# A change to a kernel

A Trainium2 kernel in raw Bass. Each change is traced through the code before it is run; then its result is given, and at the end why.

## The inputs

From the reference program:

~~~python
D_MODEL = 1024
BATCH = 1
SEQ = 512
DEPTH = 1
CHUNK = 64
D_MIX = D_MODEL
D_GMLP = D_MIX // 2
GMLP_GROUPS = 4
GMLP_GROUP_DIM = D_GMLP // GMLP_GROUPS
GMLP_BLOCK = 128
D_SB = D_MIX - D_GMLP
SB_HEADS = 8
SB_HEAD_DIM = D_SB // SB_HEADS
SB_QBLOCK = 128
N_EXPERTS = 64
TOP_K = 8
N_GROUPS = 8
TOPK_GROUPS = 4
D_EXPERT = D_MODEL // 4
D_SHARED = D_EXPERT
ROUTED_SCALE = 2.5
EPS = 1e-6
D_IN = 2 * D_GMLP + 3 * D_SB
kernel_name = 'hybrid_gmlp_stickbreak_moe_block'
_drawn_inputs = setup_inputs
def setup_inputs(seed: int = 0) -> dict:
    key = jax.random.key(seed)
    ks = jax.random.split(key, 24)
    n = lambda k, shape, s: jax.random.normal(k, shape, jnp.float32) * s
    L, D, E, F = DEPTH, D_MODEL, N_EXPERTS, D_EXPERT
    return {
        'x': n(ks[0], (BATCH, SEQ, D), 1.0),
        'c': n(ks[1], (BATCH, D), 1.0),
        'w_ada': n(ks[2], (L, D, 6 * D), 0.5 * D ** -0.5),
        'b_ada': n(ks[3], (L, 6 * D), 0.02),
        'g_pre_mix': 1.0 + n(ks[4], (L, D), 0.02),
        'w_in': n(ks[5], (L, D, D_IN), D ** -0.5),
        'ln_sgu_g': 1.0 + n(ks[6], (L, D_GMLP), 0.02),
        'ln_sgu_b': n(ks[7], (L, D_GMLP), 0.02),
        'w_spatial': n(ks[8], (L, GMLP_GROUPS, GMLP_BLOCK, GMLP_BLOCK), GMLP_BLOCK ** -0.5),
        'b_spatial': 1.0 + n(ks[9], (L, GMLP_GROUPS, GMLP_BLOCK), 0.1),
        'g_branch': 1.0 + n(ks[10], (L, D_MIX), 0.02),
        'w_out': n(ks[11], (L, D_MIX, D), D_MIX ** -0.5),
        'g_post_mix': 1.0 + n(ks[12], (L, D), 0.02),
        'g_pre_ffn': 1.0 + n(ks[13], (L, D), 0.02),
        'w_router': n(ks[14], (L, D, E), D ** -0.5),
        'router_bias': n(ks[15], (L, E), 0.01),
        'w_gate': n(ks[16], (L, E, D, F), D ** -0.5),
        'w_up': n(ks[17], (L, E, D, F), D ** -0.5),
        'w_down': n(ks[18], (L, E, F, D), F ** -0.5),
        'ws_gate': n(ks[19], (L, D, D_SHARED), D ** -0.5),
        'ws_up': n(ks[20], (L, D, D_SHARED), D ** -0.5),
        'ws_down': n(ks[21], (L, D_SHARED, D), D_SHARED ** -0.5),
        'g_post_ffn': 1.0 + n(ks[22], (L, D), 0.02),
    }
def setup_inputs(seed=0):
    import zlib
    import numpy as np
    out = dict(_drawn_inputs(seed))
    spreads = {}
    factors = {'g_pre_mix': 3.143,
     'ln_sgu_g': 6.824,
     'ln_sgu_b': 7.047,
     'g_branch': 4.027,
     'g_post_mix': 3.784,
     'g_post_ffn': 8.0}
    for name, (base, spread) in spreads.items():
        noise = np.random.default_rng([zlib.crc32(name.encode()), seed]).standard_normal(out[name].shape)
        drawn = base * np.exp(spread * noise) if base else spread * noise
        out[name] = __import__('jax').numpy.asarray(drawn.astype(out[name].dtype))
    for name, factor in factors.items():
        out[name] = (out[name] * factor).astype(out[name].dtype)
    return out
~~~

## The kernel

This version passes the check below. Parts that the changes do not touch are left out, as marked.

~~~python
from contextlib import ExitStack
import concourse.bass as bass
from concourse import mybir
F32 = mybir.dt.float32
F32R = mybir.dt.float32r
BF16 = mybir.dt.bfloat16
I32 = mybir.dt.int32
U32 = mybir.dt.uint32
ALU = mybir.AluOpType
ACT = mybir.ActivationFunctionType
AX_X = mybir.AxisListType.X
P = 128
D = 1024
T = 512
TT = T // P
KD = D // P
KH = KD // 2
DG = 512
GROUPS = 4
HEADS = 8
HD = 64
CHUNK = 64
E = 64
# ... lines 24 to 27 left out
F = 256
KF = F // P
# ... lines 30 to 34 left out
OVER = TOPK * T // P
# ... lines 36 to 39 left out
def block_kernel(nc, x, c, w_ada, b_ada, g_pre_mix, w_in, ln_sgu_g, ln_sgu_b, w_spatial, b_spatial,
                 g_branch, w_out, g_post_mix, g_pre_ffn, w_router, router_bias, w_gate, w_up,
                 w_down, ws_gate, ws_up, ws_down, g_post_ffn, out):
    with ExitStack() as ctx:
        def sem(name):
            return ctx.enter_context(nc.semaphore(name))
        base = 16512
        def at(name, shape, dt, off):
            return nc.alloc_sbuf_tensor_at(name, shape, dt, offset=base + off)
        KB = 1024
# ... lines 50 to 52 left out
        yall = at("yall", [P, TT, 9, D], F32, 0)
        ada = at("ada", [P, 2, 2, D], F32, 0)
        acc = at("acc", [P, 2, D], F32, 16 * KB)
        grow = at("grow", [P, D], F32, 24 * KB)
        lng = at("lng", [P, DG], F32, 28 * KB)
        lnb = at("lnb", [P, DG], F32, 30 * KB)
        h1hi = at("h1hi", [P, KD, T], F32R, 32 * KB)
        h1lo = at("h1lo", [P, KD, T], F32R, 96 * KB)
        wraw = at("wraw", [P, 2, KH, 512], F32, 48 * KB)
# ... lines 62 to 69 stand in the diff
        vv = at("vv", [P, TT, 512], F32, 128 * KB)
# ... lines 71 to 86 stand in the diff
        htlo = at("htlo", [P, KD, P], F32R, 168 * KB)
        ysb = at("ysb", [P, D], F32, 172 * KB)
        b2 = at("b2", [P, D], F32, 176 * KB)
        ga2 = at("ga2", [P, D], F32, 180 * KB)
        junk = at("junk", [P, D], F32, 184 * KB)
# ... lines 92 to 129 left out
        ysh = at("ysh", [P, 2, D], F32, 72 * KB)
# ... lines 131 to 135 left out
        bsh = small("bsh", [P, KD], F32)
        gpm = small("gpm", [P, KD], F32)
# ... lines 138 to 144 stand in the diff
        rs = small("rs", [P, 6, TT], F32)
        nt = small("nt", [P, TT], F32)
# ... lines 147 to 175 left out
        def bank(b, n=1):
            return ps[:, b * BANK:(b + n) * BANK]
        h_rows = nc.dram_tensor("h_rows", [T, D], F32, kind="Internal").ap()
        y_rows = nc.dram_tensor("y_rows", [9 * T, D], F32, kind="Internal").ap()
        c_in = sem("c_in")
        x_in = [sem(f"x_in{t}") for t in range(TT)]
# ... lines 182 to 184 left out
        ada_used = sem("ada_used")
        win_in = [sem(f"win_in{s}") for s in range(2)]
# ... lines 187 to 193 stand in the diff
        const_ok = sem("const_ok")
        pool_step = sem("pool_step")
# ... lines 196 to 203 left out
        z_ok = sem("z_ok")
        acc_ok = sem("acc_ok")
        mod_mm = sem("mod_mm")
        row_ok = sem("row_ok")
# ... lines 208 to 213 left out
        proj_mm = sem("proj_mm")
        proj_ev = sem("proj_ev")
        vmean_ok = sem("vmean_ok")
        vn_ok = sem("vn_ok")
        mixed_mm = sem("mixed_mm")
# ... lines 219 to 224 stand in the diff
        att_ok = sem("att_ok")
        att_tr = sem("att_tr")
# ... lines 227 to 232 stand in the diff
        wo_o = sem("wo_o")
        wo_x = sem("wo_x")
        h2_ok = sem("h2_ok")
# ... lines 236 to 257 left out
        w_in_sem = [[sem(f"w_in{s}{p}") for p in range(3)] for s in range(2)]
# ... lines 259 to 288 left out
        wo_v = w_out.rearrange("(k p) n -> p k n", p=P)
# ... lines 290 to 295 left out
        COLG = [DG, 0, 2 * DG, 2 * DG + 512, 2 * DG + 1024]
        PIECES = 2 * len(COLG)
# ... lines 298 to 302 left out
        AW = {j: T - P * j for j in range(TT)}
        ST_X, ST_VS, ST_V, ST_G, ST_S, ST_O = range(6)
# ... lines 305 to 308 left out
        def pair_out(ac, A, ct):
            ac.wait_ge(o_mm, 2 * ct + 2)
# ... lines 311 to 325 stand in the diff
                    sp.wait_ge(row_ok, 1)
                    sp.dma_start(grow[:, :], g_pre_ffn.partition_broadcast(P)).then_inc(grow_in, 16)
                if n == 21:
                    sp.wait_ge(row_ok, 2)
# ... lines 330 to 338 stand in the diff
            def load(e, slot, sems, before):
                for p_ in range(3):
                    before(p_)
                    load_piece(e, slot, sems, p_)
            def freed(n):
# ... lines 344 to 353 stand in the diff
            sp.wait_ge(lg_mm, 1)
            load_piece(1, 1, w_in_sem[1], 1)
            for t in range(TT):
                sp.wait_ge(sdn_ev, t + 1)
                sp.dma_start(y_rows[8 * T + t * P:8 * T + (t + 1) * P, :], ysh[:, t % 2, :])\
                  .then_inc(ysh_out[t % 2], 16)
            load_piece(1, 1, w_in_sem[1], 2)
            with sp.Fori(1, E // 2) as i:
                for s in range(2):
                    load(i * 2 + s, s, w_in_sem[s], lambda p_: freed(i * 6 + (3 * s - 5 + p_)))
            sp.wait_ge(over_ok, 1)
            n = sp.value_load(nover[0:1, 0:1], min_val=0, max_val=OVER)
            with sp.If(n > 0):
                with sp.Fori(0, n) as j:
                    e = sp.value_load(eid[0:1, bass.ds(j, 1)], min_val=0, max_val=E - 1)
                    load(e, 0, wx_in, lambda p_: freed(j * 3 + (3 * (E - 1) + 1 + p_)))
            sp.wait_ge(scattered, n * 16 + 16 * E)
            for t in range(TT):
                if t == 0:
                    sp.wait_ge(ysh_out[0], 16 * TT // 2)
                    sp.wait_ge(ysh_out[1], 16 * TT // 2)
                sp.dma_start(yall[:, t], y_v[t]).then_inc(y_in[t], 16)
            for t in range(TT):
                sp.wait_ge(out_ok, t + 1)
                sp.dma_start(out[t * P:(t + 1) * P, :], xs[:, t, :]).then_inc(out_done, 16)
            sp.wait_ge(out_done, 16 * TT)
        @block.gpsimd
        def _(gp):
# ... lines 382 to 403 left out
            gp.sem_inc(const_ok, 1)
            for i in range(PIECES + 1):
                if i < PIECES:
# ... lines 407 to 415 left out
                if i >= 1:
                    j = i - 1
                    gp.wait_ge(wphi_ok, j + 1)
                    gp.tensor_tensor(wplo[:, j % 2, KH // 2:], wraw[:, j % 2, KH // 2:],
                                     wphi[:, j % 2, KH // 2:].bitcast(F32), ALU.subtract).then_inc(wplo_pool, 1)
            gp.wait_ge(proj_mm, 4 * PIECES)
            then(gp.memset(restart[:, :], 0.0))
# ... lines 423 to 435 stand in the diff
            for t in range(TT):
                then(gp.iota(vtab[:, t, :, 0], [[0, COLS]], base=t * P, channel_multiplier=0,
# ... lines 438 to 440 left out
            gp.sem_inc(const_ok, 1)
            def gather(b):
                gp.wait_ge(idx_ok, b + 1)
                gp.sem_inc(gather_go, 1)
# ... lines 445 to 447 left out
            def scatter(b):
                gp.wait_ge(y_ok, b + 1)
                gp.wait_ge(idxs_ok, b + 1)
                gp.sem_inc(scatter_go, 1)
# ... lines 452 to 454 left out
            def low_raw(b, wslot, rslot, piece):
                gp.wait_ge(hi_ok, b * 3 + (piece + 1))
                c0 = 2048 - POOL_K * 256
                gp.tensor_tensor(part(wlo, wslot, piece, c0, 2048), raw[:, rslot, piece, c0:2048],
                                 part(whi, wslot, piece, c0, 2048).bitcast(F32), ALU.subtract)\
                  .then_inc(lo_pool, 1)
            def one(b, wslot, rslot, first):
                low_raw(b, wslot, rslot, 0)
                low_raw(b, wslot, rslot, 1)
                gather(b + 1)
# ... lines 465 to 471 stand in the diff
            gp.wait_ge(idx_ok, 1)
            gp.indirect_dma_start(out=hg[:, :, :].rearrange("p k q -> p (k q)"), out_offset=None,
# ... lines 474 to 488 left out
            gp.sem_inc(fill_ok, 1)
# ... lines 490 to 499 left out
        def _(ac):
            A = nc.scalar.activation
# ... lines 502 to 506 left out
            def load(dst, src):
                ac.dma_start(dst, src).then_inc(vec_in, 16)
            load(bsc[:, :], b_ada[SC1 * D:(SC1 + 1) * D].rearrange("(p k) -> p k", k=KD))
            load(bsh[:, :], b_ada[SH1 * D:(SH1 + 1) * D].rearrange("(p k) -> p k", k=KD))
            load(gpm[:, :], g_pre_mix.rearrange("(p k) -> p k", k=KD))
            load(wsp[:, :, :], w_spatial.rearrange("g i j -> i g j"))
            with nc.allow_non_contiguous_dma(reason="two short vectors by column"):
                load(gb[:, :], g_branch.rearrange("(k p) -> p k", p=P))
# ... lines 515 to 517 left out
            load(ga1[:, :], b_ada[GA1 * D:(GA1 + 1) * D].partition_broadcast(P))
            load(a2[:, :], b_ada[SC2 * D:(SC2 + 1) * D].partition_broadcast(P))
            load(b2[:, :], b_ada[SH2 * D:(SH2 + 1) * D].partition_broadcast(P))
            load(ga2[:, :], b_ada[GA2 * D:(GA2 + 1) * D].partition_broadcast(P))
# ... lines 522 to 524 left out
            A(sc_col[:, :], c_col[:, :], ACT.Silu).then_inc(sc_ok, 1)
            roots = [0]
            def take_root(st, c0=0, c1=TT):
                roots[0] += 1
                ac.wait_ge(var_ok, roots[0])
                A(root[:, st, c0:c1], var[:, st, c0:c1], ACT.Sqrt).then_inc(root_ok, 1)
            for t in range(TT):
                ac.wait_ge(x_in[t], 16)
# ... lines 533 to 538 stand in the diff
                    ac.wait_ge(proj_mm, 4 * (i - 1))
                A(wphi[:, i % 2], wraw[:, i % 2], ACT.Copy).then_inc(wphi_ok, 1)
            ac.wait_ge(ab_ok, 1)
            for k in range(KD):
# ... lines 543 to 545 left out
                A(h1f[:, k % 2], bank(H1_BANK[k]), ACT.Identity, bias=b1c[:, k:k + 1], scale=a1c[:, k:k + 1])\
# ... lines 547 to 549 left out
            def evacuate(g):
                for m in range(4):
                    ac.wait_ge(proj_mm, 8 * g + 4 + m + 1)
                    src = bank(m)
                    if g == 0:
                        ins = A(v_sb[:, m, :], src, ACT.Gelu_apprx_tanh, accum_out=stat[:, ST_VS, m:m + 1])
                    elif g == 1:
                        ins = A(u_sb[:, m, :], src, ACT.Gelu_apprx_tanh)
                    elif g == 2:
                        ins = A(qt[:, m, :], src, ACT.Copy, scale=HD ** -0.5)
                    elif g == 3:
                        ins = A(kt[:, m, :], src, ACT.Copy)
                    else:
                        ins = A(vv[:, m, :], src, ACT.Copy)
# ... lines 564 to 570 stand in the diff
            piece_high(3)
            piece_high(4)
            ac.wait_ge(vmean_ok, 1)
            for t in range(TT):
                ins = A(junk[:, 0:DG], v_sb[:, t, :], ACT.Square, accum_out=stat[:, ST_V, t:t + 1])
# ... lines 576 to 589 left out
            for t in range(TT):
                ins = A(junk[:, 0:DG], u_sb[:, t, :], ACT.Square, accum_out=stat[:, ST_G, t:t + 1])
# ... lines 592 to 594 left out
            for h in range(HEADS + 1):
                if h < HEADS:
# ... lines 597 to 599 left out
                    A(beta[:, h % 2], ps[:, 0:1280], ACT.Sigmoid).then_inc(beta_ok, 1)
                    A(rest[:, h % 2], ps[:, 0:1280], ACT.Sigmoid, scale=-1.0).then_inc(beta_ok, 1)
                if h >= 1:
                    g = h - 1
                    ac.wait_ge(att_tr, g + 1)
# ... lines 605 to 610 stand in the diff
            take_root(ST_X)
            def shared_silu(t):
                ac.wait_ge(sgu_mm, t + 1)
                if t >= 1:
                    ac.wait_ge(sact_ok, t)
                A(sg[:, :], bank(SH_BANK[t])[:, 0:F], ACT.Silu).then_inc(ssg_ok, 1)
            def shared_evac(t):
# ... lines 618 to 620 left out
                A(sht[:, t % 2], bank(6)[:, 0:F].rearrange("p (k q) -> p k q", k=KF), ACT.Copy)\
                    .then_inc(sat_ev, 1)
            def shared_rows(t):
# ... lines 624 to 626 left out
                A(ysh[:, t % 2, :], bank(4, 2), ACT.Copy).then_inc(sdn_ev, 1)
            def high(b, wslot, rslot, piece, landed):
                ac.wait_ge(*landed)
                A(part(whi, wslot, piece, 0, 2048), raw[:, rslot, piece, :], ACT.Copy).then_inc(hi_ok, 1)
            for t in range(TT):
                ac.wait_ge(wo_mm, t + 1)
# ... lines 633 to 636 left out
                if t >= 2:
                    ac.wait_ge(h2_ok, t - 1)
                A(o_sb[:, t % 2, :], pa, ACT.Copy, scale=rs[:, ST_G, t:t + 1]).then_inc(wo_a, 1)
                ac.wait_ge(wo_o, t + 1)
                A(junk[:, :], o_sb[:, t % 2, :], ACT.Square, accum_out=stat[:, ST_S, t:t + 1]).then_inc(sumsq, 1)
                take_root(ST_S, t, t + 1)
                ac.wait_ge(wo_x, t + 1)
                A(junk[:, :], xs[:, t, :], ACT.Square, accum_out=stat[:, ST_O, t:t + 1]).then_inc(sumsq, 1)
# ... lines 645 to 655 left out
            high(0, 0, 0, 0, (w_in_sem[0][0], 16))
            shared_rows(0)
            shared_evac(1)
            high(0, 0, 0, 1, (w_in_sem[0][1], 16))
# ... lines 660 to 666 left out
            def silu(b):
                ac.wait_ge(gu_mm, b + 1)
                A(sg[:, :], bank(2)[:, 0:F], ACT.Silu).then_inc(silu_ok, 1)
            def ht_high(b):
                ac.wait_ge(ht_tr, b + 1)
                A(hthi[:, :, :], bank(0, 2).rearrange("p (k q) -> p k q", k=KD), ACT.Copy).then_inc(hthi_ok, 1)
            def y_out(b):
                ac.wait_ge(scattered, b * 16)
                A(ysb[:, :], bank(4, 2), ACT.Copy).then_inc(y_ok, 1)
            def one(b, wslot, rslot, landed, first):
# ... lines 677 to 679 left out
                if first >= 1:
                    if first == 1:
                        ac.wait_ge(gu_mm, b)
                        A(sg[:, :], bank(2)[:, 0:F], ACT.Silu).then_inc(silu_ok, 1)
# ... lines 684 to 693 left out
                if first == 2:
                    A(ysb[:, :], bank(4, 2), ACT.Copy).then_inc(y_ok, 1)
                if first > 2:
                    y_out(b - 2)
            one(0, 0, 0, [(w_in_sem[0][p_], 16) for p_ in range(3)], 0)
            for s in range(2):
                ac.wait_ge(ysh_out[s], 16 * TT // 2)
            one(1, 1, 1, [(w_in_sem[1][p_], 16) for p_ in range(3)], 1)
            one(2, 0, 0, [(w_in_sem[0][p_], 32) for p_ in range(3)], 2)
            one(3, 1, 1, [(w_in_sem[1][p_], 32) for p_ in range(3)], 3)
            with ac.Fori(2, E // 2) as i:
                for s in range(2):
                    one(i * 2 + s, s, s, [(w_in_sem[s][p_], i * 16 + 16) for p_ in range(3)], 3)
# ... lines 707 to 716 left out
            for t in range(TT):
                ac.wait_ge(ysum_ok, t + 1)
                A(junk[:, :], yall[:, t, 0, :], ACT.Square, accum_out=stat[:, ST_S, t:t + 1]).then_inc(sumsq, 1)
                take_root(ST_S, t, t + 1)
        @block.tensor
        def _(pe):
            mm = pe.matmul
# ... lines 724 to 726 left out
            pe.wait_ge(z_ok, TT)
# ... lines 728 to 733 left out
            for ch in range(2):
                pe.wait_ge(acc_ok, ch + 1)
                cols = acc[:, ch, :].rearrange("p (q k) -> p k q", k=KD)
# ... lines 737 to 742 left out
            def modulation_row(ch):
                pe.wait_ge(acc_ok, ch + 1)
                if ch > 2:
                    pe.wait_ge(row_ok, ch - 2)
                for hf in range(2):
                    ins = mm(bank(6 + hf), ones[:, :], acc[:, ch % 2, hf * 512:(hf + 1) * 512],
                             start=True, stop=True)
                ins.then_inc(mod_mm, 1)
            def project(i):
# ... lines 752 to 756 left out
                for m in range(4):
                    if h == 0 and g >= 1:
                        pe.wait_ge(proj_ev, 4 * (g - 1) + m + 1)
                    for k in range(KH):
                        wh, wl = wphi[:, i % 2, k, :], wplo[:, i % 2, k, :]
                        hh, hl = h1hi[:, KH * h + k, :], h1lo[:, KH * h + k, :]
                        for n, (w, x_) in enumerate(((wh, hh), (wl, hh), (wh, hl))):
# ... lines 764 to 767 left out
                            ins = mm(bank(m), st, mv, start=(h == 0 and k == 0 and n == 0),
                                     stop=(h == 1 and k == KH - 1 and n == 2))
                    ins.then_inc(proj_mm, 1)
            def mix(g):
                if g >= 2:
                    pe.wait_ge(og_ok, g - 1)
                mm(bank(4 + g % 2), wspt[:, g, :], v_sb[:, :, g * P:(g + 1) * P], start=True, stop=True)\
# ... lines 775 to 781 stand in the diff
            project(0)
            project(1)
            pe.wait_ge(h1_act, KD)
            pe.wait_ge(vec_in, 16 * 13)
            for g in range(GROUPS):
                ins = transpose(bank(4)[:, g * P:(g + 1) * P], wsp[:, g, :])
# ... lines 788 to 795 left out
            pe.wait_ge(vn_ok, 1)
# ... lines 797 to 807 left out
            gated_tr(2)
            gated_tr(3)
# ... lines 810 to 816 stand in the diff
                if h >= 1:
                    pe.wait_ge(beta_ok, 2 * h)
                for t in (3, 2, 0, 1):
                    mm(ps[:, ZOFF[t]:ZOFF[t] + ZW[t]], qt[r0:r0 + HD, ct, t * P:(t + 1) * P],
                       kt[r0:r0 + HD, ct, 0:ZW[t]], start=(t != 0), stop=True, skip_group_check=True)
                for t in (3, 2, 0, 1):
                    o = ZOFF[t] + P * t
                    ins = mm(ps[:, o:o + P], identb[:, :], negmask[:, :], start=False, stop=True,
# ... lines 825 to 835 left out
                ins.then_inc(att_tr, 1)
            def values_mm(h):
# ... lines 838 to 844 stand in the diff
                             skip_group_check=True)
                ins.then_inc(o_mm, 1)
            def squares_mm(ct):
                pe.wait_ge(o_ev, ct + 1)
                for t in range(TT):
                    ins = mm(ps[:, 7 * BANK + 4 * t + ct:7 * BANK + 4 * t + ct + 1], sq[:, t * P:(t + 1) * P],
                             ones[:, 0:1], start=True, stop=True)
                ins.then_inc(ss_mm, 1)
            for h in range(HEADS + 2):
                if h < HEADS:
# ... lines 855 to 857 left out
                if 1 <= h <= HEADS:
                    weights_tr(h - 1)
                if h >= 4 and h % 2 == 0:
                    squares_mm((h - 4) // 2)
            squares_mm(3)
# ... lines 863 to 869 stand in the diff
                    pe.wait_ge(h2_ev, t - 1)
# ... lines 871 to 878 stand in the diff
                for k in range(KD):
                    ins = transpose(ps[:, (t % 2) * 4 * BANK + k * P:(t % 2) * 4 * BANK + (k + 1) * P],
                                    h2p[:, t % 2, k, :])
                ins.then_inc(h2_tr, 1)
            def router(t):
                pe.wait_ge(h2_ev, t + 1)
                for k in range(KD):
                    ins = mm(ps[:, 2 * BANK + t * E:2 * BANK + (t + 1) * E], h2t[:, k, t * P:(t + 1) * P],
                             wr[:, k, :], start=(k == 0), stop=(k == KD - 1))
                if t == TT - 1:
                    ins.then_inc(lg_mm, 1)
            def shared_up(t):
                if t == 3:
                    pe.wait_ge(sact_ok, 1)
                for k in range(KD):
                    ins = mm(bank(SH_BANK[t]), h2t[:, k, t * P:(t + 1) * P], wsgu[:, :, k, :],
                             start=(k == 0), stop=(k == KD - 1))
                ins.then_inc(sgu_mm, 1)
            def shared_tr(t):
                pe.wait_ge(sact_ok, t + 1)
                if t == 0:
                    pe.wait_ge(h2_ok, TT)
                for k in range(KF):
                    ins = transpose(bank(6)[:, k * P:(k + 1) * P], act_s[:, k, :])
                ins.then_inc(sat_tr, 1)
            def shared_down(t):
# ... lines 905 to 907 left out
                for hf in range(2):
                    for k in range(KF):
                        ins = mm(bank(4 + hf), sht[:, t % 2, k, :], wsd[:, k, hf * 512:(hf + 1) * 512],
# ... lines 911 to 1015 left out
            mm(ps[:, 6 * BANK + 128:6 * BANK + 128 + OVER], ones[0:E, :], jm[:, :], start=True, stop=True)\
# ... lines 1017 to 1027 left out
        def _(v):
# ... lines 1029 to 1036 left out
            def factor(st, width, c0=0, c1=TT, src=None, wait=True):
                if wait:
                    sums[0] += 1
                    v.wait_ge(sumsq, sums[0])
                vv_, rr, r = var[:, st, c0:c1], root[:, st, c0:c1], rs[:, st, c0:c1]
                V.tensor_scalar(vv_, stat[:, st, c0:c1] if src is None else src, 1.0 / width, EPS,
                                ALU.mult, ALU.add).then_inc(var_ok, 1)
                vars_[0] += 1
                v.wait_ge(root_ok, vars_[0])
                then(V.reciprocal(r, rr))
                then(V.tensor_tensor(nt[:, c0:c1], r, r, ALU.mult))
# ... lines 1048 to 1058 stand in the diff
                if q == 0 and ch >= 2:
                    v.wait_ge(mod_mm, ch - 1)
                v.wait_ge(ada_in[n % 2], 16 * (n // 2 + 1))
                for r in range(2):
                    k = 2 * q + r
                    src = ada[:, n % 2, r, :]
                    if k == 0:
                        ins = V.tensor_scalar(acc[:, ch % 2, :], src, sc_col[:, 0:1], None, ALU.mult)
                    else:
                        ins = V.scalar_tensor_tensor(out=acc[:, ch % 2, :], in0=src, scalar=sc_col[:, k:k + 1],
                                                     in1=acc[:, ch % 2, :], op0=ALU.mult, op1=ALU.add)
                    if r == 0:
                        then(ins)
                    else:
                        ins.then_inc(ada_used, 1)
# ... lines 1074 to 1081 stand in the diff
            then(V.scalar_tensor_tensor(out=a1c[:, :], in0=m[:, 0:KD], scalar=1.0, in1=bsc[:, :],
                                        op0=ALU.add, op1=ALU.add))
            then(V.tensor_tensor(a1c[:, :], a1c[:, :], gpm[:, :], ALU.mult))
            V.tensor_tensor(b1c[:, :], m[:, KD:2 * KD], bsh[:, :], ALU.add).then_inc(ab_ok, 1)
            v.wait_ge(ab_ok, 1)
            def piece_low(i):
                v.wait_ge(wphi_ok, i + 1)
                V.tensor_tensor(wplo[:, i % 2, 0:KH // 2], wraw[:, i % 2, 0:KH // 2],
                                wphi[:, i % 2, 0:KH // 2].bitcast(F32), ALU.subtract).then_inc(wplo_dve, 1)
            for k in range(KD):
                v.wait_ge(h1_act, k + 1)
                then(V.tensor_copy(h1hi[:, k, :], h1f[:, k % 2]))
                V.tensor_tensor(h1lo[:, k, :], h1f[:, k % 2], h1hi[:, k, :].bitcast(F32), ALU.subtract)\
# ... lines 1095 to 1097 left out
            def mod_row(ch, dst, gain, plus_one):
                v.wait_ge(mod_mm, ch + 1)
                if plus_one:
                    ins = V.scalar_tensor_tensor(out=dst[:, :], in0=bank(6, 2), scalar=1.0, in1=dst[:, :],
                                                 op0=ALU.add, op1=ALU.add)
                else:
                    ins = V.tensor_tensor(dst[:, :], bank(6, 2), dst[:, :], ALU.add)
                if gain:
                    then(ins)
                    v.wait_ge(grow_in, 16 * gain)
                    ins = V.tensor_tensor(dst[:, :], dst[:, :], grow[:, :], ALU.mult)
                ins.then_inc(row_ok, 1)
            def gate(g):
                v.wait_ge(mixed_mm, g + 1)
                V.scalar_tensor_tensor(out=u_sb[:, :, g * P:(g + 1) * P],
                                       in0=bank(4 + g % 2).rearrange("p (t q) -> p t q", t=TT),
                                       scalar=bsp[:, g:g + 1], in1=u_sb[:, :, g * P:(g + 1) * P],
                                       op0=ALU.add, op1=ALU.mult).then_inc(og_ok, 1)
            piece_low(1)
            for i in range(2, PIECES):
# ... lines 1118 to 1123 left out
                if i == 3:
                    v.wait_ge(proj_ev, 4)
                    then(V.tensor_scalar(nt[:, :], stat[:, ST_VS, :], -1.0 / DG, None, ALU.mult))
# ... lines 1127 to 1130 left out
                    gate(0)
                    gate(1)
# ... lines 1133 to 1138 stand in the diff
                if i == 3:
                    v.wait_ge(wsp_tr, 1)
                    then(V.tensor_copy(wspt[:, :, :], bank(4).rearrange("p (g q) -> p g q", g=GROUPS)))
                    V.memset(wspt[CHUNK:P, :, 0:CHUNK], 0.0).then_inc(wsp_ok, 1)
                if i == 4:
                    factor(ST_V, DG)
                    for t in range(TT):
                        then(V.scalar_tensor_tensor(out=v_sb[:, t, :], in0=v_sb[:, t, :],
                                                    scalar=rs[:, ST_V, t:t + 1], in1=lng[:, :],
# ... lines 1148 to 1156 stand in the diff
                then(V.tensor_tensor_scan(rest[:, h % 2, ::-1], rest[:, h % 2, ::-1], restart[:, ::-1], 1.0,
# ... lines 1158 to 1163 stand in the diff
            factor(ST_X, DG, wait=False)
            v.sem_inc(rs_sb_ok, 1)
            for t in range(TT):
                o = o_sb[:, t % 2, :]
                pb = ps[:, ((t % 2) * 4 + 2) * BANK:((t % 2) * 4 + 4) * BANK]
                v.wait_ge(wo_a, t + 1)
                V.scalar_tensor_tensor(out=o, in0=pb, scalar=rs[:, ST_X, t:t + 1], in1=o,
                                       op0=ALU.mult, op1=ALU.add).then_inc(wo_o, 1)
                factor(ST_S, D, t, t + 1)
                then(V.scalar_tensor_tensor(out=o, in0=o, scalar=rs[:, ST_S, t:t + 1], in1=ga1[:, :],
                                            op0=ALU.mult, op1=ALU.mult))
                V.tensor_tensor(xs[:, t, :], xs[:, t, :], o, ALU.add).then_inc(wo_x, 1)
                factor(ST_O, D, t, t + 1)
                then(V.scalar_tensor_tensor(out=o, in0=xs[:, t, :], scalar=rs[:, ST_O, t:t + 1], in1=a2[:, :],
                                            op0=ALU.mult, op1=ALU.mult))
# ... lines 1179 to 1181 left out
                V.tensor_tensor(h2p[:, t % 2].rearrange("p k q -> p q k"),
                                o.rearrange("p (q k) -> p q k", k=KD),
                                b2[:, :].rearrange("p (q k) -> p q k", k=KD), ALU.add).then_inc(h2_ok, 1)
            def shared_act(t):
# ... lines 1186 to 1188 left out
                V.tensor_tensor(act_s[:, :, :].rearrange("p k q -> p q k"),
                                bank(SH_BANK[t])[:, F:2 * F].rearrange("p (q k) -> p q k", k=KF),
                                sg[:, :].rearrange("p (q k) -> p q k", k=KF), ALU.mult).then_inc(sact_ok, 1)
# ... lines 1192 to 1260 left out
            def over_select():
# ... lines 1262 to 1270 left out
                V.tensor_scalar(jm[:, :], jm[:, :], -float(P), None, ALU.mult).then_inc(selx_ok, 1)
# ... lines 1272 to 1280 left out
            def onehot(b):
                src = vtab[:, :, b, :] if isinstance(b, int) else \
# ... lines 1283 to 1288 left out
            def tables(b):
# ... lines 1290 to 1304 left out
                v.sem_inc(idx_ok, 1)
            def low(b, wslot, rslot, piece):
                v.wait_ge(hi_ok, b * 3 + (piece + 1))
                c1 = 2048 - POOL_K * 256
                V.tensor_tensor(part(wlo, wslot, piece, 0, c1), raw[:, rslot, piece, 0:c1],
                                part(whi, wslot, piece, 0, c1).bitcast(F32), ALU.subtract).then_inc(lo_dve, 1)
            def times_up(b):
                v.wait_ge(silu_ok, b + 1)
                V.scalar_tensor_tensor(out=act_s[:, :, :].rearrange("p k q -> p q k"),
                                       in0=sg[:, :].rearrange("p (q k) -> p q k", k=KF), scalar=col(gater, b),
                                       in1=bank(2)[:, F:2 * F].rearrange("p (q k) -> p q k", k=KF),
                                       op0=ALU.mult, op1=ALU.mult).then_inc(act_ok, 1)
            def ht_low(b):
                v.wait_ge(hthi_ok, b + 1)
                V.tensor_tensor(htlo[:, :, :], bank(0, 2).rearrange("p (k q) -> p k q", k=KD),
                                hthi[:, :, :].bitcast(F32), ALU.subtract).then_inc(htlo_ok, 1)
            def acts_split(b):
                v.wait_ge(at_tr, b + 1)
                src = bank(3)[:, 0:F].rearrange("p (k q) -> p k q", k=KF)
                V.tensor_copy(acthi[:, :, :], src).then_inc(acthi_ok, 1)
                v.wait_ge(acthi_ok, b + 1)
                V.tensor_tensor(actlo[:, :, :], src, acthi[:, :, :].bitcast(F32), ALU.subtract).then_inc(actlo_ok, 1)
# ... lines 1327 to 1369 left out
            for t in range(TT):
# ... lines 1371 to 1377 left out
                V.tensor_tensor(xs[:, t, :], xs[:, t, :], yall[:, t, 0, :], ALU.add).then_inc(out_ok, 1)
# ... lines 1379 to 1398 left out
~~~

## The check

Each version is built for the chip and then run in the instruction-level simulator with its race detector on. The run must end, and the outputs must be finite and agree with the reference within bounds. A version can fail by a data race, a semaphore race, a deadlock, NaN or inf, wrong values, a read of memory that it has not written, or a refusal by the build. The simulator fills memory that was never written with NaN and refuses most reads of bytes that still belong to an earlier tile.

## Change 1, to the kernel above

~~~diff
--- before.py
+++ after.py
@@ -62,8 +62,12 @@
         wphi = at("wphi", [P, 2, KH, 512], F32R, 64 * KB)
         wplo = at("wplo", [P, 2, KH, 512], F32R, 80 * KB)
         h1f = at("h1f", [P, 2, T], F32, 188 * KB)
-        mixg = at("mixg", [P, 4, T], F32, 168 * KB)
-        mixs = at("mixs", [P, 4, T], F32, 96 * KB)
+        mixhi = [at("mixghi", [P, 4, T], F32R, 168 * KB),
+                 at("mixshi", [P, 4, T], F32R, 96 * KB)]
+        mixlo = [at("mixglo", [P, 4, T], F32R, 160 * KB), at("mixslo", [P, 4, T], F32R, 104 * KB)]
+        woraw = at("woraw", [P, 2, 512], F32, 42 * KB)
+        wohi = at("wohi", [P, KD, D], F32R, 48 * KB)
+        wolo = at("wolo", [P, KD, D], F32R, 0)
         qt = at("qt", [P, 4, T], F32, 112 * KB)
         kt = at("kt", [P, 4, T], F32, 120 * KB)
         h2t = at("h2t", [P, KD, T], F32, 120 * KB)
@@ -71,16 +75,15 @@
         wsd = at("wsd", [P, KF, D], F32, 40 * KB)
         ga1 = at("ga1", [P, D], F32, 136 * KB)
         a2 = at("a2", [P, D], F32, 140 * KB)
-        wo = at("wo", [P, KD, D], F32, 48 * KB)
         beta = at("beta", [P, 2, 1280], F32, 32 * KB)
         rest = at("rest", [P, 2, 1280], F32, 80 * KB)
         wsgu = at("wsgu", [P, 2, KD, F], F32, 80 * KB)
         xs = at("xs", [P, TT, D], F32, 144 * KB)
         z1 = at("z1", [P, TT, KD, P], F32, 160 * KB)
-        u_sb = at("u_sb", [P, TT, DG], F32, 160 * KB)
+        u_sb = at("u_sb", [P, TT, DG], F32, 128 * KB)
         v_sb = at("v_sb", [P, TT, DG], F32, 168 * KB)
-        sq = at("sq", [P, T], F32, 104 * KB)
-        o_sb = at("o_sb", [P, 2, D], F32, 160 * KB)
+        sq = at("sq", [P, T], F32, 46 * KB)
+        o_sb = at("o_sb", [P, 2, D], F32, 32 * KB)
         h2p = at("h2p", [P, 2, KD, P], F32, 112 * KB)
         hg = at("hg", [P, KD, P], F32, 160 * KB)
         hthi = at("hthi", [P, KD, P], F32R, 164 * KB)
@@ -138,7 +141,7 @@
         gb = small("gb", [P, KD], F32)
         bsp = small("bsp", [P, GROUPS], F32)
         rb = small("rb", [P, E], F32)
-        wr = at("wr", [P, KD, E], F32, 36 * KB)
+        wr = at("wr", [P, KD, E], F32, 190 * KB)
         stat = small("stat", [P, 6, TT], F32)
         var = small("var", [P, 6, TT], F32)
         root = small("root", [P, 6, TT], F32)
@@ -187,7 +190,9 @@
         wphi_ok = sem("wphi_ok")
         wplo_dve = sem("wplo_dve")
         wplo_pool = sem("wplo_pool")
-        wo_in = sem("wo_in")
+        wo_in = [sem(f"wo_in{s}") for s in range(2)]
+        wohi_ok = sem("wohi_ok")
+        wolo_ok = sem("wolo_ok")
         wsgu_in = sem("wsgu_in")
         wsd_in = sem("wsd_in")
         wr_in = sem("wr_in")
@@ -219,6 +224,7 @@
         og_ok = sem("og_ok")
         og_tr = sem("og_tr")
         og_ev = sem("og_ev")
+        og_lo = sem("og_lo")
         z_mm = sem("z_mm")
         restart_ok = sem("restart_ok")
         beta_ok = sem("beta_ok")
@@ -227,6 +233,8 @@
         a_ok = sem("a_ok")
         o_mm = sem("o_mm")
         o_ev = sem("o_ev")
+        o_lo = sem("o_lo")
+        rs_x_ok = sem("rs_x_ok")
         ss_mm = sem("ss_mm")
         wo_mm = sem("wo_mm")
         wo_a = sem("wo_a")
@@ -311,15 +319,16 @@
             if ct >= 1:
                 ac.wait_ge(ss_mm, ct)
             A(sq[:, :], bank(6), ACT.Square)
-            A(mixs[:, ct, :], bank(6), ACT.Copy, scale=gb[:, 4 + ct:5 + ct]).then_inc(o_ev, 1)
+            A(mixhi[1][:, ct, :], bank(6), ACT.Copy, scale=gb[:, 4 + ct:5 + ct]).then_inc(o_ev, 1)
         block = ctx.enter_context(nc.Block())
         @block.sync
         def _(sp):
             sp.dma_start(c_col[:, :], c.rearrange("(p k) -> p k", k=KD)).then_inc(c_in, 16)
-            for t in range(TT):
-                sp.dma_start(xs[:, t, :], x[t * P:(t + 1) * P, :]).then_inc(x_in[t], 16)
             for n in range(4 * len(CHUNKS)):
                 g, q = CHUNKS[n // 4], n % 4
+                if n == 2:
+                    for t in range(TT):
+                        sp.dma_start(xs[:, t, :], x[t * P:(t + 1) * P, :]).then_inc(x_in[t], 16)
                 if n >= 2:
                     sp.wait_ge(ada_used, n - 1)
                 if n == 16:
@@ -330,9 +339,6 @@
                     sp.dma_start(grow[:, :], g_post_ffn.partition_broadcast(P)).then_inc(grow_in, 16)
                 sp.dma_start(ada[:, n % 2, :, :], ada_v[:, 2 * q:2 * q + 2, g * D:(g + 1) * D])\
                   .then_inc(ada_in[n % 2], 16)
-            sp.wait_ge(row_ok, 4)
-            sp.wait_ge(vn_ok, 1)
-            sp.wait_ge(proj_mm, 4 * PIECES)
             def load_piece(e, slot, sems, p_):
                 sp.dma_start(raw[:, slot, p_, :], (wg_v, wu_v, wd_v)[p_][bass.ds(e, 1)].rearrange("e p f -> p (e f)"))\
                   .then_inc(sems[p_], 16)
@@ -344,10 +350,12 @@
                 sp.wait_ge(hi_ok, n)
                 sp.wait_ge(lo_dve, n)
                 sp.wait_ge(lo_pool, n)
-            for p_ in range(3):
-                load_piece(0, 0, w_in_sem[0], p_)
-            load_piece(1, 1, w_in_sem[1], 0)
-            for t in range(TT):
+            for t in range(TT):
+                if t == TT - 1:
+                    sp.wait_ge(wo_mm, TT)
+                    for p_ in range(3):
+                        load_piece(0, 0, w_in_sem[0], p_)
+                    load_piece(1, 1, w_in_sem[1], 0)
                 sp.wait_ge(h2_ok, t + 1)
                 sp.dma_start(h_rows[t * P:(t + 1) * P, :], h2p[:, t % 2].rearrange("p k q -> p (k q)"))\
                   .then_inc(h2_out[t % 2], 16)
@@ -423,13 +431,26 @@
             for t in range(TT):
                 ins = gp.memset(restart[:, ZOFF[t] + ZW[t] - 1:ZOFF[t] + ZW[t]], 1.0)
             ins.then_inc(restart_ok, 1)
-            for k in range(0, KD, 4):
-                gp.dma_start(wo[:, k:k + 4, :], wo_v[:, k:k + 4, :]).then_inc(wo_in, 16)
+            gp.wait_ge(row_ok, 4)
+            for n in range(2 * KD + 1):
+                if n < 2 * KD:
+                    if n >= 2:
+                        gp.wait_ge(wohi_ok, n - 1)
+                        gp.wait_ge(wolo_ok, n - 1)
+                    gp.dma_start(woraw[:, n % 2], wo_v[:, n // 2, (n % 2) * 512:(n % 2 + 1) * 512])\
+                      .then_inc(wo_in[n % 2], 16)
+                if n >= 1:
+                    j = n - 1
+                    gp.wait_ge(wohi_ok, j + 1)
+                    cols = slice((j % 2) * 512, (j % 2 + 1) * 512)
+                    gp.tensor_tensor(wolo[:, j // 2, cols], woraw[:, j % 2], wohi[:, j // 2, cols].bitcast(F32),
+                                     ALU.subtract).then_inc(wolo_ok, 1)
             gp.wait_ge(o_mm, HEADS)
             gp.wait_ge(a_ok, HEADS)
             gp.dma_start(wsgu[:, 0], ws_gate.rearrange("(p k) f -> p k f", k=KD)).then_inc(wsgu_in, 16)
             gp.dma_start(wsgu[:, 1], ws_up.rearrange("(p k) f -> p k f", k=KD)).then_inc(wsgu_in, 16)
             gp.dma_start(wr[:, :, :], w_router.rearrange("(p k) e -> p k e", k=KD)).then_inc(wr_in, 16)
+            gp.wait_ge(h2_ok, 1)
             gp.dma_start(wsd[:, :, :], ws_down.rearrange("(p k) n -> p k n", k=KF)).then_inc(wsd_in, 16)
             gp.memset(posb[:, :, E:COLS], -1.0)
             then(gp.memset(vtab[:, :, :, :], 0.0))
@@ -465,7 +486,7 @@
                 low_raw(b, wslot, rslot, 2)
                 if first != 0 and first != 1:
                     scatter(b - 2)
-            gp.wait_ge(h2_ok, TT)
+            gp.wait_ge(wo_mm, TT)
             then(gp.memset(hg[:, :, :], 0.0))
             gp.wait_ge(h2_out[0], 16 * TT // 2)
             gp.wait_ge(h2_out[1], 16 * TT // 2)
@@ -533,6 +554,10 @@
                 ins = A(junk[:, :], xs[:, t, :], ACT.Square, accum_out=stat[:, ST_X, t:t + 1])
                 ins.then_inc(sumsq, 1) if t == TT - 1 else then(ins)
             take_root(ST_X)
+            ac.wait_ge(rs_x_ok, 1)
+            for t in range(TT):
+                A(z1[:, t].rearrange("p k q -> p q k"), xs[:, t, :].rearrange("p (q k) -> p q k", k=KD),
+                  ACT.Copy, scale=rs[:, ST_X, t:t + 1]).then_inc(z_ok, 1)
             def piece_high(i):
                 ac.wait_ge(win_in[i % 2], 16 * (i // 2 + 1))
                 if i >= 2:
@@ -564,7 +589,7 @@
                     ins.then_inc(proj_ev, 1)
             def gated_out(k):
                 ac.wait_ge(og_tr, k + 1)
-                A(mixg[:, k, :], bank(4 + k % 2), ACT.Copy, scale=gb[:, k:k + 1]).then_inc(og_ev, 1)
+                A(mixhi[0][:, k, :], bank(4 + k % 2), ACT.Copy, scale=gb[:, k:k + 1]).then_inc(og_ev, 1)
             piece_high(1)
             piece_high(2)
             evacuate(0)
@@ -605,6 +630,11 @@
                     if g >= 2:
                         ac.wait_ge(o_mm, g - 1)
                     A(at_sb[:, g % 2, :], ps[:, 3 * BANK:3 * BANK + 1280], ACT.Copy).then_inc(a_ok, 1)
+                if h < HEADS:
+                    for n in (2 * h, 2 * h + 1):
+                        ac.wait_ge(wo_in[n % 2], 16 * (n // 2 + 1))
+                        A(wohi[:, n // 2, (n % 2) * 512:(n % 2 + 1) * 512], woraw[:, n % 2], ACT.Copy)\
+                            .then_inc(wohi_ok, 1)
                 if h >= 3 and h % 2 == 1:
                     pair_out(ac, A, (h - 3) // 2)
             pair_out(ac, A, 3)
@@ -775,7 +805,7 @@
                     .then_inc(mixed_mm, 1)
             def gated_tr(k):
                 if k >= 2:
-                    pe.wait_ge(og_ev, k - 1)
+                    pe.wait_ge(og_lo, k - 1)
                 for t in range(TT):
                     ins = transpose(bank(4 + k % 2)[:, t * P:(t + 1) * P], u_sb[:, t, k * P:(k + 1) * P])
                 ins.then_inc(og_tr, 1)
@@ -810,7 +840,7 @@
             project(9)
             modulation_row(5)
             pe.wait_ge(proj_ev, 20)
-            pe.wait_ge(og_ev, 4)
+            pe.wait_ge(og_lo, 4)
             pe.wait_ge(row_ok, 4)
             def scores_mm(h):
                 r0, ct = HD * (h % 2), h // 2
@@ -838,7 +868,7 @@
                 r0, ct = HD * (h % 2), h // 2
                 pe.wait_ge(a_ok, h + 1)
                 if h % 2 == 0 and h >= 2:
-                    pe.wait_ge(o_ev, ct)
+                    pe.wait_ge(o_lo, ct)
                 for j in range(TT):
                     ins = mm(bank(6)[r0:r0 + HD, j * P:T], vv[:, j, h * HD:(h + 1) * HD],
                              at_sb[:, h % 2, AOFF[j]:AOFF[j] + AW[j]], start=(j == 0), stop=(j == TT - 1),
@@ -863,7 +893,8 @@
             def out_proj(t):
                 b0 = (t % 2) * 4
                 if t == 0:
-                    pe.wait_ge(wo_in, 32)
+                    pe.wait_ge(wolo_ok, 2 * KD)
+                    pe.wait_ge(o_lo, 4)
                 if t == 1:
                     pe.wait_ge(rs_sb_ok, 1)
                 if t >= 2:
@@ -871,8 +902,10 @@
                 for br in range(2):
                     for hf in range(2):
                         for k in range(4):
-                            ins = mm(bank(b0 + 2 * br + hf), (mixg, mixs)[br][:, k, t * P:(t + 1) * P],
-                                     wo[:, 4 * br + k, hf * 512:(hf + 1) * 512], start=(k == 0), stop=(k == 3))
+                            for n, (m_, w) in enumerate(((mixhi, wohi), (mixhi, wolo), (mixlo, wohi))):
+                                ins = mm(bank(b0 + 2 * br + hf), m_[br][:, k, t * P:(t + 1) * P],
+                                         w[:, 4 * br + k, hf * 512:(hf + 1) * 512],
+                                         start=(k == 0 and n == 0), stop=(k == 3 and n == 2))
                 ins.then_inc(wo_mm, 1)
             def h2_transposes(t):
                 pe.wait_ge(h2_ok, t + 1)
@@ -1048,11 +1081,6 @@
                 then(V.tensor_tensor(nt[:, c0:c1], nt[:, c0:c1], vv_, ALU.mult))
                 then(V.tensor_scalar(nt[:, c0:c1], nt[:, c0:c1], -0.5, 1.5, ALU.mult, ALU.add))
                 then(V.tensor_tensor(r, r, nt[:, c0:c1], ALU.mult))
-            factor(ST_X, D)
-            for t in range(TT):
-                V.tensor_scalar(z1[:, t].rearrange("p k q -> p q k"),
-                                xs[:, t, :].rearrange("p (q k) -> p q k", k=KD), rs[:, ST_X, t:t + 1], None,
-                                ALU.mult).then_inc(z_ok, 1)
             v.wait_ge(sc_ok, 1)
             def weigh_piece(n):
                 ch, q = n // 4, n % 4
@@ -1074,8 +1102,18 @@
                         v.wait_ge(ada_used, n + 1)
                 if q == 3:
                     v.sem_inc(acc_ok, 1)
+            def low_out(br, k, src):
+                return V.scalar_tensor_tensor(out=mixlo[br][:, k, :], in0=src,
+                                              scalar=gb[:, 4 * br + k:4 * br + k + 1],
+                                              in1=mixhi[br][:, k, :].bitcast(F32), op0=ALU.mult, op1=ALU.subtract)
+            def gated_low(k):
+                v.wait_ge(og_ev, k + 1)
+                low_out(0, k, bank(4 + k % 2)).then_inc(og_lo, 1)
             for n in range(8):
                 weigh_piece(n)
+                if n == 2:
+                    factor(ST_X, D)
+                    v.sem_inc(rs_x_ok, 1)
             v.wait_ge(vec_in, 16 * 13)
             v.wait_ge(mod_mm, 2)
             m = ps[:, 7 * BANK:7 * BANK + 2 * KD]
@@ -1133,6 +1171,9 @@
                 if i == 8:
                     gate(2)
                     gate(3)
+                if i == 9:
+                    gated_low(0)
+                    gated_low(1)
                 piece_low(i)
                 weigh_piece(2 * i + 4)
                 weigh_piece(2 * i + 5)
@@ -1148,9 +1189,14 @@
                                                     op0=ALU.mult, op1=ALU.mult))
                         ins = V.tensor_tensor(v_sb[:, t, :], v_sb[:, t, :], lnb[:, :], ALU.add)
                         ins.then_inc(vn_ok, 1) if t == TT - 1 else then(ins)
+            gated_low(2)
+            gated_low(3)
             mod_row(5, ga2, 3, False)
             factor(ST_G, DG)
             v.sem_inc(rs_g_ok, 1)
+            def pair_low(ct):
+                v.wait_ge(o_ev, ct + 1)
+                low_out(1, ct, bank(6)).then_inc(o_lo, 1)
             v.wait_ge(restart_ok, 1)
             for h in range(HEADS):
                 v.wait_ge(beta_ok, 2 * h + 2)
@@ -1158,6 +1204,9 @@
                                           ALU.mult, ALU.max))
                 V.tensor_tensor(beta[:, h % 2, 0:1279], beta[:, h % 2, 0:1279], rest[:, h % 2, 1:1280], ALU.mult)\
                     .then_inc(att_ok, 1)
+                if h >= 3 and h % 2 == 1:
+                    pair_low((h - 3) // 2)
+            pair_low(3)
             v.wait_ge(ss_mm, 4)
             then(V.tensor_reduce(stat[:, ST_X, :],
                                  ps[:, 7 * BANK:7 * BANK + 16].rearrange("p (t c) -> p t c", t=TT), AX_X, ALU.add))
~~~

### Trace

1. Hunks in order.
- Layout: `mixg`/`mixs` become F32R pairs: mixhi at 168–176 and 96–104 KB, mixlo at 160–168 and 104–112. `woraw` is at 42–46, `wohi` 48–80, `wolo` 0–32, and `wo` is removed. `u_sb` moves to 128, `sq` to 46, `o_sb` to 32, `wr` to 190.
- Semaphores: `wo_in` becomes two; `wohi_ok`, `wolo_ok`, `og_lo`, `o_lo`, `rs_x_ok` are new.
- SP: the x loads move to n == 2; three waits go; the expert loads move to t == 3 behind `wo_mm`.
- Pool: a 16-piece loop splits w_out; a wait is added before `wsd`, and the one before `hg` changes from `h2_ok` to `wo_mm`.
- ACT: writes z1, mixhi and wohi.
- PE: waits on `og_lo`, `o_lo`, `wolo_ok`; three products per k.
- DVE: `factor(ST_X)` moves after piece 2; `gated_low` and `pair_low` are new.

2. Start of kernel. SP issues ada pieces 0 and 1, then at n == 2 issues all x loads before `sp.wait_ge(ada_used, 1)`. DVE weighs pieces 0 to 2, then `factor` waits sumsq 1 and root_ok 1. ACT squares xs after x_in, posts sumsq, and `take_root` waits var_ok 1. It is still the first `factor` call, so the counters match. After `v.sem_inc(rs_x_ok, 1)` ACT writes z1 four times, making z_ok 4 = TT for PE. `factor` ends in `then(...)`, whose body is left out; `rs_g_ok` is signalled the same way. Up to the z1 writes ACT waits on nothing from pieces 3 to 7, so no cycle forms.

3. Does `u_sb` at 128–136 collide with `vv` at 128–136 (4·512·4 B = 8 KB each)? They are the same bytes. vv is written only by `evacuate(4)`, waiting proj_mm ≥ 37, inside project(9). PE issues `gated_tr(2)`, `gated_tr(3)` before `project(9)`, and the Trainium skill's TensorE page says matmuls complete in program order, so transpose reads are over. The other reader is ACT's `Square` of u_sb. The `evacuate(4)` call lies in left-out lines. Known ACT calls still owed between the ST_V squares and the ST_G squares (sum tail, root, pieces 5 to 9, evacuations 1 to 3, four `gated_out`) come to fourteen, the size of that gap, which leaves evacuation 4 for the gap after the squares. That is an inference, and it stays the main uncertainty.

4. Gated half. ACT's `gated_out` writes mixhi and posts og_ev; DVE's `gated_low(k)` waits og_ev k+1, reads bank 4 + k%2, posts og_lo; `gated_tr(k+2)` waits og_lo k+1. ACT and DVE reads of one bank are therefore ordered, and scores wait og_lo 4. Can DVE at i == 9 block? `gated_low(0)` needs transposes 0 and 1, which PE must issue before transposes 2 and 3 and so before `project(9)`; `piece_low(8)` was already issued. The two `gated_low` calls hold `piece_low(9)` only until og_ev 2, which does not need project(9). `gated_low(2)` needs og_ev 3, and precedes `factor(ST_G)`; it would hang only if `gated_out(2)` followed the ST_G root, whose call is not printed either. The count in step 3 places it earlier.

5. mixlo[0] at 160–168 overlays z1, consumed before projection. mixhi[0] keeps the old mixg bytes. mixlo[1] at 104–112 overlays h1lo, whose last read is project(9); o_ev comes much later.

6. w_out split. Pool passes `gp.wait_ge(proj_mm, 4 * PIECES)` = 40, so h1hi (32–48), wraw and wphi are dead under woraw and wohi. `row_ok` 4 is the fourth and last row, so ada, acc, grow, lng and lnb (0–32) are dead under wolo. n=0: DMA to slot 0. n=1: slot 1, then waits wohi_ok 1 and subtracts piece 0. n=2: waits wohi_ok 1, wolo_ok 1, reuses slot 0. Middle n=8: both must be 7, piece 6 being slot 0's previous one. n=16: subtract 15, wolo_ok 16 = 2·KD. ACT at h covers 2h and 2h+1; at h=7, n=15 waits wo_in[1] ≥ 128 after 8 DMAs. All match. beta ends at 42 KB exactly, woraw at 46, sq at 48.

7. Attention dependency. At PE h=4, `values_mm(2)` waits o_lo 1. DVE posts it at h=3, after att_ok 4, once o_ev 1 arrives. ACT's h=3 `pair_out(0)` needs o_mm 2, from values 0 and 1, which need a_ok 2 only. At DVE h=5, o_ev 2 needs ss_mm 1 (PE h=4, whose weights_tr(3) needs att_ok 4, already posted) and o_mm 4. At h=7, o_ev 3 needs ss_mm 2 and o_mm 6. The last pair follows the loop: o_mm 8, ss_mm 3, then o_lo 4. The exact PE call lines for scores and values are left out, but the h−2 lag follows from `range(HEADS + 2)`. No cycle appears. Bank 6 is refilled only after o_lo.

8. Output projection. t=0 waits wolo_ok 16 and o_lo 4, covering mixhi[1] through o_ev and wohi through the subtraction. Each bank's group has 4·3 = 12 matmuls, start at k=0,n=0 and stop at k=3,n=2. t=1 uses banks 4–7: bank 6's DVE reads closed at o_lo 4, bank 7's at rs_sb_ok. o_sb over beta is written after wo_mm 1, following every weights transpose on PE.

9. Are the new operands legal? `low_out` takes one PSUM tensor, one SBUF tensor and a [P,1] gb scalar, loaded under `vec_in`. Pool touches only SBUF. wo pieces are [P,512] both sides. ACT uses `Copy` with a pointer scale, already used for gb. Algebra: hi + lo = src·gb, raw = wohi + wolo; dropping lo·lo is tiny.

10. Late reuse. wsd (40–48) overlays woraw and sq; `gp.wait_ge(h2_ok, 1)` follows out_proj(0), hence wolo_ok 16, and ss_mm 4. wr at 190 follows o_mm 8, when h1f is long dead; hidden neighbours there cannot be named. hg over mixlo[0] waits wo_mm 4.

11. Removed SP waits: row_ok 4, vn_ok, proj_mm 40 protected the early raw loads. wo_mm 4 now implies all three and protects wolo. Does wo_mm 4 depend on SP's fourth h_rows store? DVE's h2p slots reuse stores 0 and 1, issued earlier, and out_proj(3) needs h2_ev 2. No. raw piece (1,1) follows lg_mm, after the final o_sb read.

12. Weighing: no certain fault was found. The riskiest access is vv over u_sb, closed on PE by `project(9)` following `gated_tr(3)` and on ACT by the `var_ok` wait of the ST_G root, which the inferred call order puts between the squares and `evacuate(4)`. A pass is forecast, with residual risk in left-out placements (race first, hang second).

Verdict before the run: it passes the check (chance of passing: 79 in 100).

### Result

The version passed the check.

## Why change 1 passed

A near version failed with a data race:

~~~text
RaceCondition: Single-core race (core 0)
WRITE(mixglo_66) without proper synchronization with prior op READ(u_sb_83) which is PE instruction #451, but this WRITE is only synchronized with PE instructions through #450.
Prior Instruction I-1862 :  PE Matmult out=[dt.float32@ps_set+2560:[[4096, 128], [1, 128]]] in=[dt.float32@ident_111_set:[[128, 128], [1, 128]], dt.float32@u_sb_83_set+128:[[2048, 128], [1, 128]]] start_tensor_calc=True stop_tensor_calc=True is_transpose=True tile_size=(128, 128) tile_position=(0, 0) 
[cut]
~~~

From that version to this one:

~~~diff
--- before.py
+++ after.py
@@ -81,5 +81,5 @@
         xs = at("xs", [P, TT, D], F32, 144 * KB)
         z1 = at("z1", [P, TT, KD, P], F32, 160 * KB)
-        u_sb = at("u_sb", [P, TT, DG], F32, 160 * KB)
+        u_sb = at("u_sb", [P, TT, DG], F32, 128 * KB)
         v_sb = at("v_sb", [P, TT, DG], F32, 168 * KB)
         sq = at("sq", [P, T], F32, 46 * KB)
~~~

The riskiest place is the new `mixlo[0]` at 160 to 168 KB, written by `gated_low` while later gated transposes are still to run. The line that keeps it right is `u_sb = at("u_sb", [P, TT, DG], F32, 128 * KB)`.

In the near version `u_sb` began at 160 KB. `mixlo[0][:, 0, :]` is 512·4 = 2 KB, exactly the row of `u_sb[:, 0, :]`. `gated_low(0)` waits only `og_ev` 1, which follows the transposes of k = 0. The message's read is `u_sb_83_set+128`, into `ps_set+2560` = bank 5: `gated_tr(1)`, t = 0. It is PE #451, and the write is ordered through #450, likely the last transpose of k = 0. Nothing orders k = 1 before the write.

At 128 to 136 KB `u_sb` shares bytes with `vv` instead. `evacuate(4)` first waits `proj_mm` 8·4 + 4 + 1 = 37, reached inside `project(9)`, which PE issues after `gated_tr(3)`. The Trainium skill's TensorE page has matmuls complete in order. That ACT's own reads of `u_sb` precede `evacuate(4)` rests on left-out lines; the pass agrees.

The rule, from the message and the code: a write over another tensor's bytes must be ordered after every remaining read of them. In the kernel before the change `mixg` stood at 168 KB, clear of `u_sb` at 160 to 168.

On a chip. No chip run of this version is shown, and a pass in the simulator leaves that open.

The trace in hindsight. The forecast was right. Step 3 decided it, with `u_sb` at 128 KB and 37 on `proj_mm`. Its sentence "The other reader is ACT's `Square` of u_sb" is incomplete: DVE's `gate` also reads `u_sb`, as `in1`, and writes it, and the step did not trace that use against `evacuate(4)`. One sentence of step 4 is false: "`gated_low(0)` needs transposes 0 and 1"; it waits `og_ev` 1, so k = 0 alone suffices. That gap is what the near version's race used. Step 5 checked `mixlo[0]` against z1 and did not name the `u_sb` move as what frees those bytes. Step 3's fourteen-call count for ACT and step 4's place for `gated_out(2)` were inferences over left-out lines; steps 7 and 11 also leaned on such lines (the values lag, where `raw` lies). The pass settles these doubts for the simulator.

To carry over. When a change puts a new tensor where another lived, compare the semaphore count its first write waits for with the last read of the old tensor, since a wait on the first of several transposes does not cover the others.
